# A change to a kernel

A Trainium2 kernel in raw Bass. Each change is traced through the code before it is run; then its result is given, and at the end why.

## The inputs

From the reference program:

~~~python
D_MODEL = 2048
BATCH = 1
SEQ = 128
DEPTH = 1
DEC_BATCH = 1
DEC_SEQ = 512
PAST_LEN = 256
GRID_W = 64
N_HEADS = 16
Q_LORA = 512
KV_LORA = 256
D_NOPE = 128
D_ROPE = 64
D_V = 128
ROPE_FREQS = D_ROPE // 4
ROPE_BASE = 10000.0
Q_BLOCK = 128
GM_WIDTH = 2048
GM_GROUPS = 8
GM_GC = GM_WIDTH // GM_GROUPS
CHUNK = 128
N_EXPERTS = 16
D_FF_EXPERT = D_MODEL // 2
EC_FACTOR = 2
IN_SPLITS = (Q_LORA, KV_LORA, D_ROPE, GM_WIDTH, GM_WIDTH, D_MODEL, D_MODEL)
IN_WIDTH = sum(IN_SPLITS)
EPS = 1e-6
kernel_name = "hybrid_mla_gmlp_ec_diffusion_step"
_drawn_inputs = setup_inputs
def setup_inputs(seed: int = 0) -> dict:
    key = jax.random.key(seed)
    ks = jax.random.split(key, 32)
    f = jnp.float32
    nrm = lambda k, shape, s: jax.random.normal(k, shape, f) * s
    L, D, H = DEPTH, D_MODEL, N_HEADS
    return {
        'x_prompt': nrm(ks[0], (BATCH, SEQ, D), 1.0),
        'x_sample': nrm(ks[1], (DEC_BATCH, DEC_SEQ, D), 1.0),
        'c': nrm(ks[2], (DEC_BATCH, D), 1.0),
        'cache_ckv': nrm(ks[3], (DEC_BATCH, L, PAST_LEN, KV_LORA), 1.0),
        'cache_krope': nrm(ks[4], (DEC_BATCH, L, PAST_LEN, D_ROPE), 1.0),
        'c_ctx': nrm(ks[5], (D,), 1.0),
        'g_attn': 1.0 + nrm(ks[6], (L, D), 0.02),
        'g_ffn': 1.0 + nrm(ks[7], (L, D), 0.02),
        'w_ada': nrm(ks[8], (L, D, 6 * D), 0.5 * D ** -0.5),
        'b_ada': nrm(ks[9], (L, 6 * D), 0.02),
        'w_in': nrm(ks[10], (L, D, IN_WIDTH), D ** -0.5),
        'g_qa': 1.0 + nrm(ks[11], (L, Q_LORA), 0.02),
        'w_qb': nrm(ks[12], (L, Q_LORA, H * (D_NOPE + D_ROPE)), Q_LORA ** -0.5),
        'g_kv': 1.0 + nrm(ks[13], (L, KV_LORA), 0.02),
        'w_uk': nrm(ks[14], (L, KV_LORA, H, D_NOPE), KV_LORA ** -0.5),
        'w_uv': nrm(ks[15], (L, KV_LORA, H, D_V), KV_LORA ** -0.5),
        'w_o_mla': nrm(ks[16], (L, H * D_V, D), (H * D_V) ** -0.5),
        'g_sgu': 1.0 + nrm(ks[17], (L, GM_WIDTH), 0.02),
        'w_s': nrm(ks[18], (L, GM_GROUPS, CHUNK, CHUNK), CHUNK ** -0.5),
        'b_s': 1.0 + nrm(ks[19], (L, GM_GROUPS, CHUNK), 0.02),
        'w_o_gm': nrm(ks[20], (L, GM_WIDTH, D), GM_WIDTH ** -0.5),
        'w_out': nrm(ks[21], (L, D, D), D ** -0.5),
        'w_router': nrm(ks[22], (L, D, N_EXPERTS), D ** -0.5),
        'w_e1': nrm(ks[23], (L, N_EXPERTS, D, D_FF_EXPERT), D ** -0.5),
        'w_e3': nrm(ks[24], (L, N_EXPERTS, D, D_FF_EXPERT), D ** -0.5),
        'w_e2': nrm(ks[25], (L, N_EXPERTS, D_FF_EXPERT, D), D_FF_EXPERT ** -0.5),
        'g_final': 1.0 + nrm(ks[26], (D,), 0.02),
    }
def setup_inputs(seed=0):
    import zlib
    import numpy as np
    out = dict(_drawn_inputs(seed))
    spreads = {}
    factors = {'cache_ckv': 8.0,
     'cache_krope': 8.0,
     'g_attn': 2.893,
     'g_ffn': 8.0,
     'g_qa': 8.0,
     'w_qb': 2.703,
     'g_kv': 2.708,
     'w_uk': 3.105,
     'g_sgu': 8.0,
     'b_s': 8.0,
     'g_final': 2.896}
    for name, (base, spread) in spreads.items():
        noise = np.random.default_rng([zlib.crc32(name.encode()), seed]).standard_normal(out[name].shape)
        drawn = base * np.exp(spread * noise) if base else spread * noise
        out[name] = __import__('jax').numpy.asarray(drawn.astype(out[name].dtype))
    for name, factor in factors.items():
        out[name] = (out[name] * factor).astype(out[name].dtype)
    return out
~~~

## The kernel

This version passes the check below. Parts that the changes do not touch are left out, as marked.

~~~python
from contextlib import ExitStack
import numpy as np
import concourse.bass as bass
from concourse import mybir
ALU = mybir.AluOpType
ACT = mybir.ActivationFunctionType
AX = mybir.AxisListType
F32 = mybir.dt.float32
F32R = mybir.dt.float32r
U32 = mybir.dt.uint32
P = 128
D = 2048
KT = D // P
N_CTX, N_LAT = 128, 512
N_TOK = N_CTX + N_LAT
TT = N_TOK // P
N_PAST = 256
Q_LORA, KV_LORA, D_ROPE = 512, 256, 64
HEADS, D_NOPE, D_V = 16, 128, 128
D_Q = D_NOPE + D_ROPE
ROPE_FREQS = D_ROPE // 4
# ... lines 22 to 24 left out
EXPERTS, D_FF = 16, D // 2
CAP_LAT, CAP_CTX = 2 * N_LAT // EXPERTS, 2 * N_CTX // EXPERTS
SLOTS = CAP_LAT + CAP_CTX
NC = 512
KG = 4
PIECE = KG * NC
EPS = 1e-6
KEYT = (N_TOK + N_PAST) // P
N_KEY = KEYT * P
# ... lines 34 to 41 left out
        self.hi, self.split, self.used = sem(f"{name}_hi"), sem(f"{name}_split"), sem(f"{name}_used")
# ... lines 43 to 46 left out
    def new(self, name, shape, dtype):
        size = 4 * int(np.prod(shape[1:]))
        t = self.nc.alloc_sbuf_tensor_at(name, list(shape), dtype, offset=self.at)
        self.at += (size + 31) // 32 * 32
        assert self.at <= SBUF_TO, (name, self.at)
        return t
def phase_semaphores(ctx, nc, M):
    made = []
    ctx.callback(lambda: M.finished.append(made))
    def sem(name):
        made.append(nc.alloc_semaphore(name))
        return made[-1]
    return sem
def clear_finished(nc, M):
    while M.finished:
        nc.clear_and_free_semaphores(M.finished.pop())
# ... lines 63 to 72 left out
def product(pe, out, x_hi, x_lo, w_hi, w_lo, first, last):
    pe.matmul(out, x_hi, w_hi, start=first, stop=False)
    pe.matmul(out, x_hi, w_lo, start=False, stop=False)
    return pe.matmul(out, x_lo, w_hi, start=False, stop=last)
# ... lines 77 to 81 left out
def dense_piece(pe, st, n, g, wslot, W, x_hi, x_lo, acc, acc_ready, acc_free, evacuated, width=NC):
# ... lines 83 to 99 left out
def phase_front(nc, M, I, W, O):
    m = Map(nc, M.phase_at)
    hT_at = m.at
    M.hT_hi = m.new("hT_hi", [P, KT, N_TOK], F32R)
    M.hT_lo = m.new("hT_lo", [P, KT, N_TOK], F32R)
    M.hT_end = m.at
    half = 4 * (KT // 2) * N_TOK
# ... lines 107 to 115 left out
    M.qk_at = m.at
# ... lines 117 to 133 left out
    M.qaT_hi, M.qaT_lo = (m.new(f"qaT_{h}", [P, KG, N_TOK], F32R) for h in ("hi", "lo"))
    m.at = kr_at
    M.krT_hi, M.krT_lo = (m.new(f"krT_{h}", [P, N_KEY], F32R) for h in ("hi", "lo"))
# ... lines 137 to 142 left out
    M.wv_at = m.at = kr_at + 2 * 4 * N_KEY
# ... lines 144 to 159 left out
    M.hw_raw = [part.new(f"hw_raw{n}", [P, split_width(n) + (0 if n else 2 * HW_V)], F32) for n in range(2)]
    M.hw_hi, M.hw_lo = (part.new(f"hw_{h}", [P, 2, HW_K + HW_N + HW_R], F32R) for h in ("hi", "lo"))
    first = Map(nc, M.phase_at)
    M.third_v = [first.new(f"v_{h}2", [P, KEYT, D_V], F32R) for h in ("hi", "lo")]
    M.ckvT_hi, M.ckvT_lo = (first.new(f"ckvT_{h}", [P, 2, N_KEY], F32R) for h in ("hi", "lo"))
    M.rope_table = Map(nc, W.hi_at + 8 * PIECE).new("rope_cols_sb", [P, 2, N_TOK], F32)
    M.hw_in, M.kv_in, M.tab_in = [M.pool_sem("hw_in0"), M.pool_sem("hw_in1")], M.pool_sem("kv_in"), M.pool_sem("tab_in")
    N_CH = 2 + 4 * D // NC
# ... lines 168 to 171 left out
    ADA2_AT = [n for n in range(2 * KG, KG * N_CH - KG) if n not in (2 * KG + 1, 2 * KG + 3)]
    ADA2_AT = sorted(ADA2_AT + [n for n in range(10 * KG, KG * N_CH) if n % KG == 3 and n != 55][:BLOCKS * KT - len(ADA2_AT)])
    assert len(ADA2_AT) == BLOCKS * KT
    with ExitStack() as ctx:
        sem = phase_semaphores(ctx, nc, M)
        ps = [ctx.enter_context(nc.psum_tensor(f"i_ps{b}", [P, NC], F32)) for b in range(8)]
        def n_stores(c):
            return min(max(c - GV, 0), 4) + max(c - GA, 0)
        ident0, ident_ok, pack_in, c_sil, c_zero, c_ok, one0, one_ok = (
            sem(n) for n in ("ident0", "ident_ok", "pack_in", "c_sil", "c_zero", "c_ok", "one0", "one_ok"))
        x_in = [sem(f"x_in{b}") for b in range(3)]
# ... lines 183 to 188 left out
        acc_ready, acc_free = sem("in_acc_ready"), sem("in_acc_free")
        b_landed, b_acc, b_sum, b_row = [sem("ada2_in0"), sem("ada2_in1")], sem("ada2_acc"), sem("ada2_sum"), sem("ada2_row")
        st_sem = [M.pool_sem(f"in_store{t}") for t in range(TT)]
        b_in, mod_out = M.pool_sem("i_b_in"), M.pool_sem("i_mod_out")
        consts, consts2, past_in = M.pool_sem("qk_consts"), M.pool_sem("gm_consts"), M.pool_sem("past_in")
        ctx_out, gv_in, back_in = M.pool_sem("ctx_out"), M.pool_sem("gv_in"), M.pool_sem("qk_back_in")
        q_out, kv_out = [M.pool_sem(f"q_out{b}") for b in range(3)], [M.pool_sem(f"kv_out{b}") for b in range(2)]
        g_out = [M.pool_sem(f"gm_out{t}") for t in range(TT)]
        M.front_stored = [(st_sem[t], 16 * n_stores(N_CH)) for t in range(TT)] + [(mod_out, 64 * BLOCKS)]
        q_sq, q_var, q_std, q_inv, q_hat, q_tr, q_hi, q_lo = (sem(f"q_{n}") for n in ("sq", "var", "std", "inv", "hat", "tr", "hi", "lo"))
        k_sq, k_var, k_std, k_inv, k_hat, k_tr, k_hi, k_lo = (sem(f"k_{n}") for n in ("sq", "var", "std", "inv", "hat", "tr", "hi", "lo"))
# ... lines 200 to 206 stand in the diff
            return t[:, n % 2, 0:KG * WIDTH[n // KG]]
        def wait_chunk(engine, c, t):
# ... lines 209 to 212 left out
        @block.sync
        def _(sp):
            def load_x(t):
                if t >= 3:
                    sp.wait_ge(x_tr, 4 * (t - 2))
                sp.dma_start(x_row[t % 3][:], x_tile(I, t)).then_inc(x_in[t % 3], 16)
            def load_ada(n):
                if n >= 4:
                    sp.wait_ge(a_used, n - 3)
                sp.dma_start(W.stage[:, n % 4, :], I["w_ada1"][n // A1, n % A1]).then_inc(a_in[n % 4], 16)
# ... lines 223 to 471 left out
        def _(dve):
            def scaled(t):
# ... lines 474 to 642 left out
                if GU <= c < GA and g == 2:
                    gv_norm(c - GU)
# ... lines 645 to 651 stand in the diff
                pe.wait_ge(x_hat, t + 1)
                for q in range(4):
# ... lines 654 to 769 left out
            for c in range(1, N_CH):
                for g in range(KG):
# ... lines 772 to 781 left out
                        if GU < c <= GA and g == 1:
                            gm_turn(c - GU - 1, t)
# ... lines 784 to 789 stand in the diff
    return HW_K + HW_N + (0 if n % 2 else HW_R)
def load_head(sp, M, I, n):
    sp.dma_start(M.hw_raw[n % 2][:], I["w_heads_b" if n % 2 else "w_heads_a"][n // 2]).then_inc(M.hw_in[n % 2], 16)
def phase_heads(nc, M, I, W):
    raw, part_hi, part_lo = M.hw_raw, M.hw_hi, M.hw_lo
# ... lines 795 to 806 left out
    M.x_raw_at = M.phase_at + 4 * (2 * KT + KG) * N_TOK
    M.x_raw = Map(nc, M.x_raw_at).new("xT_raw", [P, 2, KG, N_TOK], F32)
    M.proj_w_in, M.proj_x_in = [M.pool_sem(f"proj_w_in{b}") for b in range(4)], [M.pool_sem(f"proj_x_in{b}") for b in range(2)]
    M.x_hi, M.x_lo = (Map(nc, M.phase_at + 4 * h * KT * N_TOK).new(f"xT_{name}", [P, KT, N_TOK], F32R) for h, name in enumerate(("hi", "lo")))
    M.first_w_lo = Map(nc, M.phase_at + 4 * 2 * KT * N_TOK).new("w_first_lo", [P, PIECE], F32R)
    m = Map(nc, M.phase_at)
    ckvT_hi, ckvT_lo = M.ckvT_hi, M.ckvT_lo
    m.at += 3 * 4 * 2 * N_KEY
    two = lambda name, shape: [[m.new(f"{name}_{h}{b}", shape, F32R) for h in ("hi", "lo")] for b in range(2)]
    qn, kn, v = two("qn", [P, N_TOK]), two("kn", [P, N_KEY]), two("v", [P, KEYT, D_V])
# ... lines 817 to 824 left out
    LT = N_LAT // P
# ... lines 826 to 832 stand in the diff
        rot_part, rot_sum, e_hi, e_lo = sem("rot_part"), sem("rot_sum"), sem("part_hi"), sem("part_lo")
# ... lines 834 to 844 stand in the diff
            return t[:, b, 0:HW_K]
# ... lines 846 to 860 left out
        def own(n):
            return slice(D_ROPE * (n % 2), D_ROPE * (n % 2) + D_ROPE)
        def lat_scores(a, u):
            return pair[(0, 2, 3, 0)[u] if a == HEADS - 1 else 2 + u % 2][:, :, 0:HALF]
        def ctx_scores(a):
            return pair[0 if a == HEADS - 1 else 2][:, 0, HALF:HALF + P]
        def cols(u):
            return slice(2 * (u % 2), 2 * (u % 2) + 1)
        @block.sync
        def _(sp):
            def next_head(n):
                sp.wait_ge(w_lo, n - 1)
                if n % 2 == 0:
# ... lines 874 to 886 stand in the diff
                    for n in range(1, KG):
                        sp.dma_start(W.stage[:, n, :], I["w_o_gm"][0, n]).then_inc(M.proj_w_in[n], 16)
                sp.wait_ge(o_ev, a + 1)
# ... lines 890 to 895 stand in the diff
        def _(act):
            def weights(n):
# ... lines 898 to 904 stand in the diff
                act.wait_ge(raw_in[0], 16 * (j + 1))
                if j:
                    act.wait_ge(pv, 2 * j)
                act.activation(wv[0][:], v_raw(), ACT.Copy).then_inc(wv_hi, 1)
            def evac_qn(n):
                act.wait_ge(pq, n + 1)
                act.activation(qn[n % 2][0][:].rearrange("p (c n) -> p c n", c=2), pair[0][:, :, 0:N_TOK // 2], ACT.Copy).then_inc(e_hi, 1)
            def evac_qr(n):
# ... lines 913 to 919 stand in the diff
                for h in range(2):
                    dst, src = v_halves(n, h)
                    ins = act.activation(dst[0], src, ACT.Copy)
                ins.then_inc(e_hi, 1)
            def exp(a, u):
# ... lines 925 to 927 left out
                act.activation(prob[u % 2][:].rearrange("p (c n) -> p c n", c=2), lat_scores(a, u), ACT.Exp, bias=red[:, 1, cols(u)],
                               scale=SM_SCALE, accum_out=red[:, 2, cols(u)]).then_inc(exp_ok, 1)
            def turn_hi(a, u):
# ... lines 931 to 934 left out
                if u == 0:
                    if a >= 2:
                        act.wait_ge(o_done, a - 1)
                    act.activation(pTc[a % 2][0][:], ctx_scores(a), ACT.Copy)
                act.activation(pT[a % 2][0][:, :, bass.ts(u, P)].rearrange("p (c k) q -> p c k q", c=2),
                               lat_scores(a, u).rearrange("p c (k q) -> p c k q", q=P), ACT.Copy).then_inc(pt_hi, 1)
# ... lines 941 to 950 left out
            def x_hi(k):
# ... lines 952 to 959 left out
            for a in range(LAST):
# ... lines 961 to 976 left out
                turn_hi(a, 2)
# ... lines 978 to 983 stand in the diff
            evac_v(LAST)
            turn_hi(LAST, 0)
            act.wait_ge(M.proj_x_in[0], 16)
            x_hi(0)
            x_hi(1)
            exp(LAST, 2)
            turn_hi(LAST, 1)
            x_hi(2)
            x_hi(3)
            exp(LAST, 3)
            evac_o(LAST - 1)
# ... lines 995 to 1001 stand in the diff
            lo = lambda out, src, hi: dve.tensor_tensor(out, src, hi.bitcast(F32), ALU.subtract)
            def weights(n):
                b = n % 2
                dve.wait_ge(w_hi, n + 1)
                w = slice(0, split_width(n))
                lo(part_lo[:, b, w], raw[b][:, w], part_hi[:, b, w]).then_inc(w_lo, 1)
            def weights_v(j):
                dve.wait_ge(wv_hi, j + 1)
                lo(wv[1][:], v_raw(), wv[0][:]).then_inc(wv_lo, 1)
            def evac_qn(n):
                dve.wait_ge(e_hi, 4 * n + 1 if n else 2)
                lo(qn[n % 2][1][:].rearrange("p (c n) -> p c n", c=2), pair[0][:, :, 0:N_TOK // 2],
                   qn[n % 2][0][:].rearrange("p (c n) -> p c n", c=2)).then_inc(e_lo, 1)
            def rotate(j):
# ... lines 1016 to 1021 left out
                dve.tensor_tensor(dst[:, toks], pair[1][:, j % 2, 0:N_TOK // 2], table[:, 0, toks], ALU.mult).then_inc(rot_part, 1)
# ... lines 1023 to 1040 left out
            def top(a, u):
# ... lines 1042 to 1073 left out
            for a in range(LAST):
# ... lines 1075 to 1083 left out
                top(a, 1)
                turn_lo(a, 0)
                divide(a, 1)
                if a + 2 < HEADS:
                    rotate(a + 2)
                top(a, 2)
# ... lines 1090 to 1093 left out
                top(a, 3)
                turn_lo(a, 2)
# ... lines 1096 to 1101 stand in the diff
            divide(LAST, 0)
            divide(LAST, 1)
            evac_v(LAST)
            turn_lo(LAST, 0)
            top(LAST, 2)
            turn_lo(LAST, 1)
            divide(LAST, 2)
            top(LAST, 3)
# ... lines 1110 to 1123 stand in the diff
        def _(pe):
            def proj_q(n):
                b = n % 2
                pe.wait_ge(w_lo, n + 1)
                pe.wait_ge(e_lo, 4 * n - 1 if n else 1)
                for half in range(2):
                    ins = q_half(pair[0], half, q_part(part_hi, b), q_part(part_lo, b))
                ins.then_inc(pq, 1)
            def proj_rope(j):
                if j >= 2:
                    pe.wait_ge(w_lo, 2 * (j // 2) + 1)
                    pe.wait_ge(e_lo, 4 * (j - 1))
                q_half(pair[1], j % 2, rope_part(part_hi), rope_part(part_lo)).then_inc(pr, 1)
            def q_half(out, half, hi, lo):
                c = bass.ts(half, N_TOK // 2)
                for k in range(KG):
                    ins = product(pe, out[:, half, 0:N_TOK // 2], hi[:, k, :], lo[:, k, :], M.qaT_hi[:, k, c], M.qaT_lo[:, k, c],
                                  k == 0, k == KG - 1)
# ... lines 1142 to 1152 stand in the diff
                        ins = product(pe, pair[0][:, half, 0:N_KEY // 2], k_part(part_hi, b)[:, bass.ts(k, P)],
                                      k_part(part_lo, b)[:, bass.ts(k, P)], ckvT_hi[:, k, c], ckvT_lo[:, k, c],
                                      k == 0, k == 1)
                ins.then_inc(pk, 1)
            def proj_v(n):
                if n:
                    pe.wait_ge(rot_sum, min(n + 2, HEADS))
                if n >= 2:
                    pe.wait_ge(o_ev, n - 1)
                pe.wait_ge(wv_lo, n // 2 + 1)
                for i, t in enumerate(v_tiles(n)):
                    for k in range(2):
                        ins = product(pe, v_bank(n)[:, i // 2, bass.ts(i % 2, 2 * D_V)], ckvT_hi[:, k, bass.ts(t, P)], ckvT_lo[:, k, bass.ts(t, P)],
                                      wv[0][:, k, :], wv[1][:, k, :], k == 0, k == 1)
                ins.then_inc(pv, 1)
            def scores(a, u):
                b = a % 2
                if u == 0:
                    pe.wait_ge(e_lo, 4 * a + 3)
# ... lines 1172 to 1200 left out
            def mix(a):
                b = a % 2
                pe.wait_ge(e_lo, 4 * a + 8 if a + 1 < HEADS else 4 * a + 4)
                pe.wait_ge(pt_lo, tile(a, 3))
                pe.wait_ge(rot_sum, min(a + 4, HEADS))
# ... lines 1206 to 1209 left out
                ins.then_inc(o_done, 1)
            def mix_last():
                a, b = HEADS - 1, (HEADS - 1) % 2
                v_hi, v_lo = v[(a + 1) % 3]
                pe.wait_ge(e_lo, 4 * a + 4)
                pe.wait_ge(pt_lo, tile(a, 2))
                pe.wait_ge(o_ev, a)
                product(pe, pair[1][:, 1, 0:N_CTX], v_hi[:, 0, :], v_lo[:, 0, :], pTc[b][0][:], pTc[b][1][:], True, True)
                for q in (slice(0, N_LAT - P), slice(N_LAT - P, N_LAT)):
                    if q.start:
                        pe.wait_ge(pt_lo, tile(a, 3))
                    out = pair[1][:, 1, N_CTX:N_CTX + P] if q.start else pair[1][:, 0, q]
                    for k in range(LAT_KEYS // P):
# ... lines 1223 to 1229 stand in the diff
            proj_v(0)
            LAST = HEADS - 1
            for a in range(LAST):
# ... lines 1233 to 1238 left out
                if a + 2 < HEADS:
                    proj_rope(a + 2)
                proj_k(a + 1)
# ... lines 1242 to 1244 left out
                    mix(a - 1)
                scores(a, 3)
# ... lines 1247 to 1252 stand in the diff
            proj_v(LAST)
            turn(LAST, 0)
# ... lines 1255 to 1261 left out
def phase_projects(nc, M, I, W):
    m = Map(nc, M.phase_at)
    x_hi, x_lo = M.x_hi, M.x_lo
# ... lines 1265 to 1267 left out
    x_raw = M.x_raw
# ... lines 1269 to 1279 left out
    M.logitT = m.new("logitT", [P, N_TOK], F32)
    M.stats = m.new("r_stats", [P, 4, TT], F32)
    M.softmax = m.new("r_softmax", [P, 4, TT], F32)
    M.logits = m.new("logits", [P, TT, EXPERTS], F32)
    M.part_sum = m.new("part_sum", [P, EXPERTS], F32)
# ... lines 1285 to 1292 left out
    M.xg = [[wide(first_xg[:, i, t, :]) for t in range(TT)] for i in range(2)]
    M.xg.append([wide(third_xg[:, t, :] if t < 4 else more[:, t, :]) for t in range(TT)])
    M.xg.append([wide(last_xg[:, t, :]) for t in range(TT)])
    N_CH = D // NC
    GM, MLA, OUT = range(3)
    XT = {GM: M.obT, MLA: M.oaT, OUT: M.mT}
    WT = {GM: I["w_o_gm"], MLA: I["w_o_mla"], OUT: I["w_out"]}
    PER = KG * N_CH
# ... lines 1301 to 1311 stand in the diff
        turn_out = [M.pool_sem(f"proj_turn_out{b}") for b in range(2)]
        res, tr, tr_ev = sem("res"), sem("tr"), sem("tr_ev")
        w_r_in, shift_in, ones_ok = sem("w_router_in"), sem("shift2_in"), sem("ones_ok")
        gain_in, gain_ok, xg_ok, sq_ok = M.pool_sem("proj_gain_in"), sem("gain2_ok"), sem("xg_ok"), sem("sq_ok")
# ... lines 1316 to 1325 stand in the diff
            return N_CH * s + i
        def wait_acc(engine, s, i, t):
            if t < TT - 1:
                engine.wait_ge(acc_ready, (TT - 1) * chunk(s, i) + t + 1)
            else:
                engine.wait_ge(w_used, KG * (chunk(s, i) + 1))
        def wait_free_group(engine, s, g):
            if s:
                engine.wait_ge(w_used, PER * s - KG + g + 1)
        def x_at(s, g):
            return KG * s + g
        @block.sync
        def _(sp):
            def load_w(n):
                sp.wait_ge(w_split, n - 3)
                sp.dma_start(stage(n), WT[n // PER][(n % PER) // KG, n % KG]).then_inc(w_in[n % 4], 16)
            def load_x(s, g):
                if x_at(s, g) >= 2:
                    sp.wait_ge(x_l, x_at(s, g) - 1)
                if s == MLA and g == 0:
                    for b in range(2):
                        sp.wait_ge(M.o_out[b], 16 * (HEADS // 2))
                if s == OUT:
                    for b in range(2):
# ... lines 1350 to 1356 stand in the diff
                s, r = n // PER, n % PER
# ... lines 1358 to 1371 left out
            for q in range(4):
                sp.wait_ge(w_split, N_PIECES - 3 + q)
                sp.dma_start(W.stage[:, q, :], I["w_e1"][0, q]).then_inc(M.ew_landed[q], 16)
        @block.gpsimd
        def _(pool):
# ... lines 1377 to 1390 left out
                pool.dma_start(g_row, I["g_ffn"][:, bass.ts(i, NC)].to_broadcast((P, NC))).then_inc(gain_in, 16)
# ... lines 1392 to 1397 stand in the diff
            for t in range(TT - 1):
# ... lines 1399 to 1401 left out
            for j in range(4):
# ... lines 1403 to 1408 stand in the diff
                        n = TT * i + t
# ... lines 1410 to 1438 left out
        def _(act):
# ... lines 1440 to 1458 left out
            def last_hi():
                wait_free_group(act, OUT, KG - 1)
                for t in range(TT):
                    n = TT * (N_CH - 1) + t
                    act.wait_ge(tr, n + 1)
                    act.activation(x_hi[:, KT - KG:KT, bass.ts(t, P)], ps[5 + n % 2][:].rearrange("p (j n) -> p j n", j=KG), ACT.Copy).then_inc(x_h, 1)
# ... lines 1465 to 1471 left out
            def xg_turned(i, t):
# ... lines 1473 to 1477 left out
                    dst, src = wide(xg_T), ps[5]
# ... lines 1479 to 1485 stand in the diff
            for n in range(KG, N_PIECES):
# ... lines 1487 to 1506 left out
            act.activation(ones[:, 0:1], M.ident[:, 0:1], ACT.Sqrt)
# ... lines 1508 to 1514 stand in the diff
        def _(dve):
            sub = lambda out, src, hi: dve.tensor_tensor(out, src, hi.bitcast(F32), ALU.subtract)
            def weights(n):
                dve.wait_ge(w_h, n + 1)
                sub(W.lo[:, n % 2, :], stage(n), W.hi[:, n % 2, :]).then_inc(w_split, 1)
            def x_part(s, g):
                dve.wait_ge(x_h, x_at(s, g))
                sub(x_lo[:, KG * g:KG * g + KG, :], x_raw[:, g % 2], x_hi[:, KG * g:KG * g + KG, :]).then_inc(x_l, 1)
            def last_lo():
                for t in range(TT):
                    dve.wait_ge(x_h, 3 * KG - 2 + t + 1)
                    sub(x_lo[:, KT - KG:KT, bass.ts(t, P)], ps[5 + (TT * (N_CH - 1) + t) % 2][:].rearrange("p (j n) -> p j n", j=KG),
                        x_hi[:, KT - KG:KT, bass.ts(t, P)]).then_inc(x_l, 1)
            def gains(i):
                dve.wait_ge(gain_in, 48 * (i + 1))
                for r in range(2):
                    dve.scalar_tensor_tensor(gain[:, r, :], gain[:, r, :], 1.0, g_row, ALU.add, ALU.mult).then_inc(gain_ok, 1)
# ... lines 1532 to 1540 left out
            def shift_products():
# ... lines 1542 to 1544 left out
                for r in range(2):
                    dve.tensor_tensor(shift_w[:, :, r, :], w_rp[:], shift_c[:, r, :].rearrange("p (k e) -> p k e", e=1).to_broadcast((P, KT, EXPERTS)),
                                      ALU.mult).then_inc(shift_mul, 1)
            def last_added(t):
# ... lines 1549 to 1551 left out
                dve.tensor_tensor(M.logitT[:, bass.ts(t, P)], M.logitT[:, bass.ts(t, P)], ps[L_BANK[t]][:, 0:P], ALU.add).then_inc(logit_sum, 1)
            def logit_added(i):
# ... lines 1554 to 1556 left out
                for a, b, src in ((0, P, ps[6][:, 0:P]), (P, N_TOK, ps[7][:])):
                    if i:
                        ins = dve.tensor_tensor(M.logitT[:, a:b], M.logitT[:, a:b], src, ALU.add)
# ... lines 1560 to 1562 left out
            def row_stats():
                dve.wait_ge(sq_ok, TT * N_CH)
                dve.tensor_tensor(squares[:, 0:2, :], squares[:, 0:2, :], squares[:, 2:4, :], ALU.add).then_inc(sum2, 1)
# ... lines 1566 to 1572 stand in the diff
                dve.reciprocal(M.stats[:, 3, :], M.stats[:, 2, :]).then_inc(inv, 1)
                dve.wait_ge(inv, 1)
                dve.wait_ge(logit, TT * N_CH + 1)
                dve.tensor_tensor(M.logits[:], ps[0][:, 0:TT * EXPERTS].rearrange("p (t e) -> p t e", e=EXPERTS), by_tile(M.stats[:, 3, :]), ALU.mult).then_inc(scaled, 1)
# ... lines 1577 to 1584 stand in the diff
                if s == OUT:
                    dve.wait_ge(gate_in, 32 * (i + 1))
                for t in range(TT):
                    wait_acc(dve, s, i, t)
                    dve.wait_ge(side_in[t], 16 * (c + 1 if s == GM else 2 * c + 2 - N_CH if s == MLA else c + 1 + N_CH))
                    if s == OUT:
                        if i + t:
                            dve.wait_ge(res, TT * c + t)
                        dve.tensor_tensor(res_tmp, ps[t][:], gate[:, min(t, 1), :], ALU.mult).then_inc(acc_free, 1)
                        dve.wait_ge(acc_free, TT * c + t + 1)
                        dve.tensor_tensor(side[:, t, :], side[:, t, :], res_tmp, ALU.add).then_inc(res, 1)
# ... lines 1596 to 1599 left out
                    elif s == MLA:
                        dve.tensor_tensor(side[:, t, :], ps[t][:], side[:, t, :], ALU.mult).then_inc(acc_free, 1)
                        dve.wait_ge(acc_free, TT * c + t + 1)
                        dve.tensor_tensor(more[:, t, :], side[:, t, :], more[:, t, :], ALU.add).then_inc(res, 1)
                    else:
# ... lines 1605 to 1612 stand in the diff
            for n in range(KG, N_PIECES):
                weights(n)
# ... lines 1615 to 1647 left out
        @block.tensor
        def _(pe):
            def dense(n, t):
                s, i, g = n // PER, (n % PER) // KG, n % KG
                c = chunk(s, i)
                if t == 0:
                    pe.wait_ge(w_split, n + 1)
                    if i == 0 and n:
# ... lines 1656 to 1663 stand in the diff
                if t == TT - 1:
                    ins.then_inc(w_used, 1)
                elif g == KG - 1:
                    ins.then_inc(acc_ready, 1)
            def turn(i, t):
                n = TT * i + t
                pe.wait_ge(res, TT * chunk(MLA, i) + t + 1)
                if i == N_CH - 1:
                    if t >= 2:
                        pe.wait_ge(x_l, 3 * KG - 1 + t - 1)
# ... lines 1674 to 1750 left out
def phase_experts(nc, M, I, W, O):
    PB, NP = 8, 24
    N0 = 2 * PB
    SEL = 3 * EXPERTS
# ... lines 1755 to 1780 left out
    st, sm, logits = M.stats, M.softmax, M.logits
# ... lines 1782 to 1805 left out
    stage = lambda slot: W.stage[:, slot, :] if slot < 4 else more_stage[slot - 4][:]
# ... lines 1807 to 1809 left out
    with ExitStack() as ctx:
        sem = phase_semaphores(ctx, nc, M)
        pair = [ctx.enter_context(nc.psum_tensor(f"e_ps{b}", [P, 2, NC], F32)) for b in range(4)]
# ... lines 1813 to 1815 left out
        x_tr, x_hi, x_lo, sil_ok, hid_ok, h_tr, h_hi, h_lo, y_ev = (
            sem(f"e_{n}") for n in ("x_tr", "x_hi", "x_lo", "sil_ok", "hid_ok", "h_tr", "h_hi", "h_lo", "y_ev"))
        inv, ex, ex_inv, aff_ok, aff_tr, backs, picked, picks, pick_tr, pick_ok = (
# ... lines 1819 to 1825 left out
        block = ctx.enter_context(nc.Block(no_gpsimd_drain=True))
# ... lines 1827 to 2049 left out
        def _(dve):
            dve.sem_inc(s.split, NS)
            sub = lambda out, src, part: dve.tensor_tensor(out, src, part.bitcast(F32), ALU.subtract)
            def lo(n, j, i):
                slot = j % NS
                w = j % NW if i is None else (N0 + j) % NW
                piece_lo(dve, s, n, W.lo[:, w, :], stage(slot), W.hi[:, w, :])
# ... lines 2057 to 2075 left out
            def out(e, c, n_end):
# ... lines 2077 to 2080 left out
                half = lambda t: t[:, bass.ts(c, D // 2)].rearrange("p (c n) -> p c n", c=2)
# ... lines 2082 to 2133 left out
            lat, ctx, back = slice(0, EXPERTS), slice(EXPERTS, 2 * EXPERTS), slice(2 * EXPERTS, SEL)
# ... lines 2135 to 2238 left out
        def _(pe):
# ... lines 2240 to 2252 left out
            def up(n, q, w, out, t_hi=xT_hi, t_lo=xT_lo):
                pe.wait_ge(s.split, n + 1 + NS)
                for j in range(2):
                    k = 2 * q + j
                    for c in range(2):
                        cols = slice(j * D_FF + c * NC, j * D_FF + (c + 1) * NC)
# ... lines 2259 to 2266 left out
            def last_up(n, w):
                pe.wait_ge(s.split, n + 1 + NS)
                for c in range(2):
                    for j in range(2):
                        k = KT - 2 + j
                        cols = slice(j * D_FF + c * NC, j * D_FF + (c + 1) * NC)
# ... lines 2273 to 2280 left out
            def down(e, n, c, q, w):
# ... lines 2282 to 2284 left out
                for j in range(2):
                    k = 2 * q + j
                    for cc in range(2):
                        cols = slice(j * D // 2 + cc * NC, j * D // 2 + (cc + 1) * NC)
                        ins = product(pe, pair[2 + c][0:SLOTS, cc, :], hT_hi[:, k, :], hT_lo[:, k, :], W.hi[:, w, cols], W.lo[:, w, cols], k == 0, k == HK - 1)
                ins.then_inc(s.used, 1)
            def down_plain(c, q, j):
                pe.wait_ge(s.landed[j % NS], 16 * (N0 // NS + NP // NS * (LAST - 1) + j // NS + 1))
                for jj in range(2):
                    k = 2 * q + jj
                    for cc in range(2):
                        cols = slice(jj * D // 2 + cc * NC, jj * D // 2 + (cc + 1) * NC)
# ... lines 2297 to 2371 left out
def rope_angles():
    t = np.arange(N_LAT)
    inv = 1.0 / (10000.0 ** (np.arange(ROPE_FREQS, dtype=np.float32) / ROPE_FREQS))
    inv = inv.astype(np.float32)
    return np.stack([(t // 64).astype(np.float32)[:, None] * inv, (t % 64).astype(np.float32)[:, None] * inv], 1)
def constants():
# ... lines 2378 to 2384 left out
    return {"rope_rows": np.concatenate([cos, sin], 1),
# ... lines 2386 to 2392 stand in the diff
    M.pool_sem = lambda name: outer.enter_context(nc.semaphore(name))
    keep = Map(nc, SBUF_FROM)
    M.ident = keep.new("ident", [P, P], F32)
    M.c_st = keep.new("c_st", [P, KT, 32], F32)
    W.at = keep.at
    W.stage = keep.new("w_stage", [P, 4, PIECE], F32)
    W.hi_at = keep.at
    W.hi = keep.new("w_hi", [P, 3, PIECE], F32R)
    W.lo_at = keep.at
    W.lo = keep.new("w_lo", [P, 3, PIECE], F32R)
    M.phase_at = keep.at
    dram = lambda name, shape: nc.dram_tensor(name, shape, F32, kind="Internal").ap()
    M.mod = dram("mod", [2, 6 * D])
    M.acts = dram("acts", [N_TOK, 4 * D])
    M.oaT = dram("oaT", [D, N_TOK])
    M.ma = dram("ma", [N_TOK, D])
    M.mT = dram("mT", [D, N_TOK])
    M.xn = dram("xn", [N_TOK, D])
    M.h2 = dram("h2", [N_TOK, D + 16])
    M.obT = dram("obT", [D, N_TOK])
# ... lines 2413 to 2424 stand in the diff
def pieces(w, width):
# ... lines 2426 to 2434 left out
def front_inputs(c, c_ctx, g_attn, w_ada, b_ada):
# ... lines 2436 to 2442 left out
    cols = np.concatenate([cs, by_tile(b[0:D]), by_tile(b[D:2 * D]), by_tile(g)], 1)
# ... lines 2444 to 2460 left out
def kernel(**inputs):
# ... lines 2462 to 2464 left out
    arrays, I, O = {}, {}, {}
# ... lines 2466 to 2469 left out
    w_in = np.asarray(inputs["w_in"])[0]
# ... lines 2471 to 2474 left out
    for name, a in {**rest, **constants(), **front_inputs(**front), **mix_inputs(**mix), **head_weights(**own)}.items():
        a = np.ascontiguousarray(laid_out(name, np.asarray(a)))
        arrays[f"in_{name}"] = a
        I[name] = nc.dram_tensor(f"in_{name}", a.shape, mybir.dt.from_np(a.dtype), kind="ExternalInput").ap()
    for name, shape in _OUTS.items():
        O[name] = nc.dram_tensor(f"out_{name}", shape, F32, kind="ExternalOutput").ap()
# ... lines 2481 to 2483 left out
~~~

## The check

Each version is built for the chip and then run in the instruction-level simulator with its race detector on. The run must end, and the outputs must be finite and agree with the reference within bounds. A version can fail by a data race, a semaphore race, a deadlock, NaN or inf, wrong values, a read of memory that it has not written, or a refusal by the build. The simulator fills memory that was never written with NaN and refuses most reads of bytes that still belong to an earlier tile.

## Change 1, to the kernel above

~~~diff
--- before.py
+++ after.py
@@ -200,7 +200,8 @@
         rot_part, rot = sem("k_rot_part"), sem("k_rot")
         g_sq, g_sum, g_var, g_std, g_inv, g_hat, g_mm, g_mix, g_tr, g_ev = (
             sem(f"gm_{n}") for n in ("sq", "sum", "var", "std", "inv", "hat", "mm", "mix", "tr", "ev"))
-        hw_h = sem("hw_first_hi")
+        hw_h, hw_l = sem("hw_first_hi"), sem("hw_first_lo")
+        M.first_k = M.pool_sem("proj_first_k")
         clear_finished(nc, M)
         block = ctx.enter_context(nc.Block(no_gpsimd_drain=True))
         def w_piece(t, n):
@@ -645,7 +646,7 @@
             for n in range(2):
                 w = slice(0, split_width(n))
                 dve.wait_ge(hw_h, n + 1)
-                dve.tensor_tensor(M.hw_lo[:, n, w], M.hw_raw[n][:, w], M.hw_hi[:, n, w].bitcast(F32), ALU.subtract)
+                dve.tensor_tensor(M.hw_lo[:, n, w], M.hw_raw[n][:, w], M.hw_hi[:, n, w].bitcast(F32), ALU.subtract).then_inc(hw_l, 1)
         @block.tensor
         def _(pe):
             def turn(t):
@@ -784,6 +785,15 @@
                     for b in range(BLOCKS):
                         if ADA2_AT[KT * b + KT - 1] == KG * c + g:
                             sum_rows(b)
+            pe.wait_ge(hw_l, 1)
+            pe.wait_ge(M.kv_in, 32)
+            pe.wait_ge(acc_free, TT * (N_CH - 1) + 2)
+            for half in range(2):
+                for k in range(2):
+                    cols = slice(half * N_KEY // 2, (half + 1) * N_KEY // 2)
+                    ins = product(pe, ps[half][:, 0:N_KEY // 2], M.hw_hi[:, 0, bass.ts(k, P)], M.hw_lo[:, 0, bass.ts(k, P)],
+                                  M.ckvT_hi[:, k, cols], M.ckvT_lo[:, k, cols], k == 0, k == 1)
+            ins.then_inc(M.first_k, 1)
 HW_K, HW_V = 2 * D_NOPE, 2 * D_V
 HW_N, HW_R = KG * D_NOPE, KG * 2 * D_ROPE
 def split_width(n):
@@ -826,7 +836,7 @@
     HALF = LAT_KEYS // 2
     with ExitStack() as ctx:
         sem = phase_semaphores(ctx, nc, M)
-        pair = [ctx.enter_context(nc.psum_tensor(f"h_ps{b}", [P, 2, NC], F32)) for b in range(4)]
+        pair = M.pair
         raw_in = M.hw_in
         w_hi, w_lo = sem("hw_hi_done"), sem("hw_lo_done")
         pq, pr, pk, pv = (sem(f"proj_{n}") for n in ("q", "rope", "k", "v"))
@@ -834,11 +844,13 @@
         s_done, mx_ok, neg_ok, exp_ok, inv_ok, p_ok, t_done, pt_hi, pt_lo, o_done, o_ev = (
             sem(n) for n in ("s_done", "mx_ok", "neg_ok", "exp_ok", "inv_ok", "p_ok", "t_done", "pt_hi", "pt_lo", "o_done", "o_ev"))
         o_out, tab_in = [M.pool_sem("o_out0"), M.pool_sem("o_out1")], M.tab_in
-        first_x_hi, first_w_hi = sem("first_x_hi"), sem("first_w_hi")
-        M.o_out = o_out
-        kv_in, wv_hi, wv_lo = M.kv_in, sem("w_v_hi_done"), sem("w_v_lo_done")
+        first_x_hi, first_x_lo, cleared = sem("first_x_hi"), sem("first_x_lo"), sem("front_cleared")
+        M.o_out, M.o_done, M.o_ev = o_out, o_done, o_ev
+        wv_hi, wv_lo = sem("w_v_hi_done"), sem("w_v_lo_done")
         clear_finished(nc, M)
-        block = ctx.enter_context(nc.Block(no_gpsimd_drain=True))
+        proj = M.proj_sem = phase_semaphores(M.ctx, nc, M)
+        M.first_x_lo, M.proj_w_hi, M.proj_w_split, M.proj_x_l = first_x_lo, proj("proj_w_hi"), proj("proj_w_split"), proj("proj_x_lo")
+        block = M.block = M.ctx.enter_context(nc.Block(no_gpsimd_drain=True))
         def tile(a, u):
             return LT * a + u + 1
         def k_part(t, b):
@@ -874,13 +886,15 @@
                     sp.wait_ge(wv_lo, n // 2)
                 load_head(sp, M, I, n)
             next_head(2)
+            sp.wait_ge(cleared, 1)
             for a in range(HEADS):
                 if a + 3 < HEADS:
                     next_head(a + 3)
                 if a == HEADS - 3:
                     sp.wait_ge(pq, HEADS)
                     sp.wait_ge(pr, HEADS)
-                    sp.dma_start(M.x_raw[:, 0], M.obT.rearrange("(g j p) n -> g p j n", g=KG, j=KG)[0]).then_inc(M.proj_x_in[0], 16)
+                    for g in range(2):
+                        sp.dma_start(M.x_raw[:, g], M.obT.rearrange("(g j p) n -> g p j n", g=KG, j=KG)[g]).then_inc(M.proj_x_in[g], 16)
                 if a == HEADS - 2:
                     sp.wait_ge(pv, HEADS)
                     sp.dma_start(W.stage[:, 0, :], I["w_o_gm"][0, 0]).then_inc(M.proj_w_in[0], 16)
@@ -890,6 +904,7 @@
                 sp.dma_start(M.oaT[bass.ts(a, D_V), :], o_sb[a % 2][:]).then_inc(o_out[a % 2], 16)
         @block.gpsimd
         def _(pool):
+            pool.sem_inc(cleared, 1)
             for stored, n in M.front_stored:
                 pool.wait_ge(stored, n)
         @block.scalar
@@ -898,7 +913,8 @@
                 b = n % 2
                 act.wait_ge(raw_in[b], 16 * (n // 2 + 1))
                 if n >= 2:
-                    act.wait_ge(pk, n - 1)
+                    if n > 2:
+                        act.wait_ge(pk, n - 2)
                     act.wait_ge(pr, n)
                 act.activation(part_hi[:, b, 0:split_width(n)], raw[b][:, 0:split_width(n)], ACT.Copy).then_inc(w_hi, 1)
             def weights_v(j):
@@ -913,7 +929,7 @@
                 act.wait_ge(rot_sum, 2 * (n // 2) + 2)
                 act.activation(qr[n % 2][own(n), :], rot[n // 2 % 2][own(n), :], ACT.Copy).then_inc(e_hi, 1)
             def evac_kn(n):
-                act.wait_ge(pk, n + 1)
+                act.wait_ge(pk if n else M.first_k, n if n else 1)
                 act.activation(kn[n % 2][0][:].rearrange("p (c n) -> p c n", c=2), pair[0][:, :, 0:N_KEY // 2], ACT.Copy).then_inc(e_hi, 1)
             def evac_v(n):
                 act.wait_ge(pv, n + 1)
@@ -978,6 +994,7 @@
                 exp(a, 3)
                 if a + 2 < HEADS:
                     evac_v(a + 1)
+            act.wait_ge(cleared, 1)
             turn_hi(LAST - 1, 3)
             exp(LAST, 0)
             exp(LAST, 1)
@@ -995,7 +1012,7 @@
             turn_hi(LAST, 2)
             turn_hi(LAST, 3)
             act.wait_ge(M.proj_w_in[0], 16)
-            act.activation(W.hi[:, 0, :], W.stage[:, 0, :], ACT.Copy).then_inc(first_w_hi, 1)
+            act.activation(W.hi[:, 0, :], W.stage[:, 0, :], ACT.Copy).then_inc(M.proj_w_hi, 1)
             evac_o(LAST)
         @block.vector
         def _(dve):
@@ -1096,6 +1113,7 @@
                 divide(a, 3)
                 if a + 2 < HEADS:
                     evac_v(a + 1)
+            dve.wait_ge(cleared, 1)
             top(LAST, 0)
             turn_lo(LAST - 1, 3)
             top(LAST, 1)
@@ -1110,14 +1128,14 @@
             divide(LAST, 3)
             def x_lo(k):
                 dve.wait_ge(first_x_hi, k + 1)
-                lo(M.x_lo[:, k, :], M.x_raw[:, 0, k, :], M.x_hi[:, k, :])
+                lo(M.x_lo[:, k, :], M.x_raw[:, 0, k, :], M.x_hi[:, k, :]).then_inc(first_x_lo if k < KG - 1 else M.proj_x_l, 1)
             x_lo(0)
             turn_lo(LAST, 2)
             turn_lo(LAST, 3)
             x_lo(1)
             dve.wait_ge(o_done, HEADS - 1)
-            dve.wait_ge(first_w_hi, 1)
-            lo(M.first_w_lo[:], W.stage[:, 0, :], W.hi[:, 0, :])
+            dve.wait_ge(M.proj_w_hi, 1)
+            lo(M.first_w_lo[:], W.stage[:, 0, :], W.hi[:, 0, :]).then_inc(M.proj_w_split, 1)
             x_lo(2)
             x_lo(3)
         @block.tensor
@@ -1142,11 +1160,7 @@
                 return ins
             def proj_k(n):
                 b = n % 2
-                if n:
-                    pe.wait_ge(e_lo, 4 * n + 1)
-                else:
-                    pe.wait_ge(w_lo, 1)
-                    pe.wait_ge(kv_in, 32)
+                pe.wait_ge(e_lo, 4 * n + 1)
                 for half in range(2):
                     for k in range(2):
                         c = slice(half * N_KEY // 2, (half + 1) * N_KEY // 2)
@@ -1223,7 +1237,7 @@
                         ins = product(pe, out, v_hi[:, k + 1, :], v_lo[:, k + 1, :], pT[b][0][:, k, q], pT[b][1][:, k, q],
                                       k == 0, k == LAT_KEYS // P - 1)
                     ins.then_inc(o_done, 1)
-            proj_k(0)
+            pe.wait_ge(w_lo, 1)
             proj_rope(0)
             proj_rope(1)
             proj_q(0)
@@ -1247,6 +1261,7 @@
                 turn(a, 2)
                 if a + 2 < HEADS:
                     proj_v(a + 1)
+            pe.wait_ge(cleared, 1)
             scores(LAST, 0)
             turn(LAST - 1, 3)
             scores(LAST, 1)
@@ -1301,11 +1316,10 @@
     N_PIECES = 3 * PER
     M.ew_landed = [M.pool_sem(f"ew_landed{n}") for n in range(8)]
     with ExitStack() as ctx:
-        new = phase_semaphores(ctx, nc, M)
-        sem = lambda n: new(f"proj_{n}")
-        ps = [ctx.enter_context(nc.psum_tensor(f"p_ps{b}", [P, NC], F32)) for b in range(8)]
-        w_in, w_h, w_split, w_used = M.proj_w_in, sem("w_hi"), sem("w_split"), sem("w_used")
-        x_in, x_h, x_l = M.proj_x_in, sem("x_hi"), sem("x_lo")
+        sem = lambda n: M.proj_sem(f"proj_{n}")
+        ps = [M.pair[b // 2][:, b % 2, :] for b in range(8)]
+        w_in, w_h, w_split, w_used = M.proj_w_in, M.proj_w_hi, M.proj_w_split, sem("w_used")
+        x_in, x_h, x_l = M.proj_x_in, sem("x_hi"), M.proj_x_l
         acc_ready, acc_free = sem("acc_ready"), sem("acc_free")
         side_in = [M.pool_sem(f"proj_side_in{t}") for t in range(TT)]
         gate_in, stored = M.pool_sem("proj_gate_in"), [M.pool_sem(f"proj_stored{t}") for t in range(TT)]
@@ -1316,10 +1330,9 @@
         xg_tr, xg_ev, logit, logit_sum = sem("xg_tr"), sem("xg_ev"), sem("logit"), sem("logit_sum")
         shift_mul, shift_sum, shift_ok = sem("shift_mul"), sem("shift_sum"), sem("shift_ok")
         part_zero, part_ok = sem("part_sum_zero"), sem("part_sum_ok")
-        sum2, var, std, inv, scaled, top = (sem(f"r_{n}") for n in ("sum2", "var", "std", "inv", "scaled", "top"))
+        sum2, std, inv, scaled = (sem(f"r_{n}") for n in ("sum2", "std", "inv", "scaled"))
         M.xn_stored, M.h2_stored = stored, [M.pool_sem(f"proj_h2_stored{i}") for i in range(D // NC)]
-        clear_finished(nc, M)
-        block = ctx.enter_context(nc.Block(no_gpsimd_drain=True))
+        block = M.block
         stage = lambda n: W.stage[:, n % 4, :]
         L_BANK = (6, 7, 5, 6, 7)
         def chunk(s, i):
@@ -1350,7 +1363,7 @@
                         sp.wait_ge(turn_out[b], 16 * ((TT * (g + 1) + 1 - b) // 2))
                 src = XT[s].rearrange("(g j p) n -> g p j n", g=KG, j=KG)[g]
                 sp.dma_start(x_raw[:, g % 2], src).then_inc(x_in[g % 2], 16)
-            for g in range(1, KG):
+            for g in range(2, KG):
                 load_x(GM, g)
             for n in range(KG, N_PIECES):
                 load_w(n)
@@ -1392,6 +1405,7 @@
             def store_row(i, t):
                 pool.wait_ge(xg_ok, TT * i + t + 1)
                 pool.dma_start(M.h2[bass.ts(t, P), bass.ts(i, NC)].rearrange("p (j n) -> p j n", j=KG), M.xg[i][t]).then_inc(M.h2_stored[i], 16)
+            pool.wait_ge(M.o_done, HEADS + 1)
             pool.memset(ones[:], 1.0).then_inc(ones_ok, 1)
             load(GM, 0, TT - 1)
             pool.wait_ge(w_used, 1)
@@ -1403,6 +1417,8 @@
                 pool.tensor_copy(M.part_sum[32 * j:32 * j + EXPERTS, :], M.ident[32 * j:32 * j + EXPERTS, 32 * j:32 * j + EXPERTS]).then_inc(part_ok, 1)
             for c in range(3 * N_CH):
                 s, i = c // N_CH, c % N_CH
+                if c == N_CH:
+                    clear_finished(nc, M)
                 for t in range(TT):
                     pool.wait_ge(res, TT * c + t + 1)
                     if s == MLA and i < N_CH - 1:
@@ -1479,7 +1495,6 @@
                 else:
                     dst, src = by_j(last_T, t), ps[t]
                 act.activation(dst, wide(src[:]), ACT.Copy).then_inc(xg_ev, 1)
-            act.sem_inc(w_h, 1)
             for g in range(1, KG):
                 weights(g)
                 x_part(GM, g)
@@ -1508,7 +1523,7 @@
             for t in range(TT):
                 square(N_CH - 1, t)
                 xg_turned(N_CH - 1, t)
-            act.wait_ge(var, 1)
+            act.wait_ge(sum2, 3)
             act.activation(M.stats[:, 2, :], M.stats[:, 1, :], ACT.Sqrt).then_inc(std, 1)
             act.activation(ones[:, 1:2], M.ident[:, 0:1], ACT.Exp)
         @block.vector
@@ -1566,7 +1581,7 @@
                 dve.wait_ge(sum2, 1)
                 dve.tensor_tensor(M.stats[:, 0, :], squares[:, 0, :], squares[:, 1, :], ALU.add).then_inc(sum2, 1)
                 dve.wait_ge(sum2, 2)
-                dve.tensor_scalar(M.stats[:, 1, :], M.stats[:, 0, :], 1.0 / D, EPS, ALU.mult, ALU.add).then_inc(var, 1)
+                dve.tensor_scalar(M.stats[:, 1, :], M.stats[:, 0, :], 1.0 / D, EPS, ALU.mult, ALU.add).then_inc(sum2, 1)
             def softmax_begun():
                 by_tile = lambda c: c.rearrange("p (t e) -> p t e", e=1).to_broadcast((P, TT, EXPERTS))
                 dve.wait_ge(std, 1)
@@ -1577,8 +1592,8 @@
                 dve.wait_ge(scaled, 1)
                 dve.tensor_tensor(M.logits[:], M.logits[:], shift_logit[:], ALU.add).then_inc(scaled, 1)
                 dve.wait_ge(scaled, 2)
-                dve.tensor_reduce(M.softmax[:, 0, :], M.logits[:], AX.X, ALU.max).then_inc(top, 1)
-                dve.wait_ge(top, 1)
+                dve.tensor_reduce(M.softmax[:, 0, :], M.logits[:], AX.X, ALU.max).then_inc(scaled, 1)
+                dve.wait_ge(scaled, 3)
                 dve.tensor_tensor(M.logits[:], M.logits[:], by_tile(M.softmax[:, 0, :]), ALU.subtract)
             def combine(s, i):
                 c = chunk(s, i)
@@ -1605,8 +1620,6 @@
                         dve.tensor_tensor(side[:, t, :], ps[t][:], side[:, t, :], ALU.mult).then_inc(acc_free, 1)
                         dve.wait_ge(acc_free, TT * c + t + 1)
                         dve.sem_inc(res, 1)
-            dve.sem_inc(w_split, 1)
-            dve.sem_inc(x_l, 1)
             for g in range(1, KG):
                 weights(g)
                 x_part(GM, g)
@@ -1656,8 +1669,12 @@
                         pe.wait_ge(x_l, x_at(s, g) + 1 if (s, g) != (OUT, KG - 1) else 3 * KG - 1 + TT)
                 if g == 0 and c:
                     pe.wait_ge(acc_free, TT * (c - 1) + t + 1)
+                if n == 0 and t == 2:
+                    pe.wait_ge(M.o_ev, HEADS)
                 for j in range(KG):
                     k = KG * g + j
+                    if n == 0 and t == 0:
+                        pe.wait_ge(*((M.first_x_lo, j + 1) if j < KG - 1 else (x_l, 1)))
                     w_lo = W.lo[:, n % 2, :] if n else M.first_w_lo[:]
                     ins = product(pe, ps[t][:], x_hi[:, k, bass.ts(t, P)], x_lo[:, k, bass.ts(t, P)],
                                   W.hi[:, n % 2, bass.ts(j, NC)], w_lo[:, bass.ts(j, NC)], k == 0, k == KT - 1)
@@ -2386,7 +2403,7 @@
             "rope_cols": np.concatenate([cos, cos, turned, turned], 1).reshape(N_TOK, 2, P).transpose(2, 1, 0).reshape(P, 2 * N_TOK)}
 def halves_first(a):
     return a.reshape(*a.shape[:-1], 2, 2, ROPE_FREQS).swapaxes(-2, -3).reshape(a.shape)
-def build(nc, I, O, phases=99):
+def build(nc, I, O):
     outer = ExitStack()
     M, W = Names(), Names()
     M.finished = []
@@ -2413,12 +2430,13 @@
     rounded = lambda name, shape: nc.dram_tensor(name, shape, F32R, kind="Internal").ap()
     M.qaT_hi_d, M.qaT_lo_d = (rounded(f"qaT_{h}_d", [TT, P, KG * P]) for h in ("hi", "lo"))
     M.kvT_hi_d, M.kvT_lo_d = (rounded(f"kvT_{h}_d", [P, 3, N_KEY]) for h in ("hi", "lo"))
-    todo = [lambda: phase_front(nc, M, I, W, O),
-            lambda: phase_heads(nc, M, I, W),
-            lambda: phase_projects(nc, M, I, W),
-            lambda: phase_experts(nc, M, I, W, O)]
-    for phase in todo[:phases]:
-        phase()
+    phase_front(nc, M, I, W, O)
+    with ExitStack() as ctx:
+        M.pair = [ctx.enter_context(nc.psum_tensor(f"h_ps{b}", [P, 2, NC], F32)) for b in range(4)]
+        M.ctx = ctx
+        phase_heads(nc, M, I, W)
+        phase_projects(nc, M, I, W)
+    phase_experts(nc, M, I, W, O)
     clear_finished(nc, M)
     nc.all_engine_barrier()
     outer.close()
~~~

### Trace

1. The hunks in order.
- Front semaphores: `hw_l` and pool semaphore `M.first_k`.
- Front DVE: the `hw_lo` split now increments `hw_l`.
- Front PE tail: head 0's K product into `ps[0]` and `ps[1]`, incrementing `first_k`.
- Heads setup: `pair = M.pair`, with `cleared`, `first_x_lo` and the project semaphores `proj_*`. The block now lives in `M.ctx`.
- Heads SP: waits for `cleared` and loads both `x_raw` slots. Pool increments `cleared`.
- Heads ACT: the `pk` counts shift by one, and the first weight increments `proj_w_hi`. Heads DVE increments `first_x_lo`, `proj_x_l` and `proj_w_split`.
- Heads PE: `proj_k(0)` is gone.
- Projects: same block and banks. The seeding `sem_inc`s are removed, `load_x` starts at 2, and Pool waits for `o_done`. Pool clears semaphores at `c == N_CH`. `var` and `top` fold into `sum2` and `scaled`. PE gains waits for `o_ev`, `first_x_lo` and `x_l`.
- Build: heads and projects share one `ctx`.

2. K product operands. PE waits `hw_l` 1. DVE increments that after `wait_ge(hw_h, 1)`, so both `hw_hi` and `hw_lo` slot 0 exist. `kv_in` 32 covers the two `ckvT` halves. Could that load be issued only in the heads block, which would hang PE? The heads SP program starts with `next_head(2)`, and its printed lines issue only head, x, weight and output DMAs. The K load therefore likely belongs to the front. The front's issuing lines are left out.

3. Banks of the K product. Each half is 448 fp32 = 1792 bytes, within a 2048-byte bank. `acc_free` must reach `TT*(N_CH-1)+2`, which is tiles 0 and 1 of the last chunk, in banks 0 and 1. The other tiles are in banks 2 to 4. Each half runs six matmuls, and the first has `start` at k = 0. That clears only its own bank's bits, as the Trainium skill's PSUM page states. The two halves use different banks.

4. The result is then read as `pair[0][:, :, 0:448]`. `i_ps0` and `i_ps1` are released, and `h_ps0` is the first two-bank tensor allocated afterwards, so it covers banks 0 and 1. Nothing writes them before ACT's `evac_kn(0)`. `proj_rope` writes `pair[1]`, and `proj_q(0)` waits `e_lo` 1. Can a read under the new name be refused? The bytes were written by matmuls, so they are not NaN. These are raw tensors at fixed banks. Whether the simulator ties ownership to the name is not shown, so this stays the one open risk.

5. `pk` counts. `proj_k(1)` now makes `pk` 1. `evac_kn(1)` waits `pk` 1, and `evac_kn(15)` waits 15, the final value. `weights(3)` waits `pk` 1, which is `proj_k(1)`, the last K reader of slot 1. `weights(2)` waits only `pr` 2. Its K reader ran on PE in the front, earlier in PE's program than those rope products, and the PSUM/TensorE pages say matmuls complete in program order. DVE's `evac_kn(0)` follows ACT's through `e_hi`. The new `pe.wait_ge(w_lo, 1)` keeps the wait that `proj_k(0)` carried.

6. Semaphore reuse. The front's semaphores are cleared and freed before `proj_*` are allocated, so a number may repeat while the clear is pending. Pool increments `cleared` after its clear. ACT waits for it before `turn_hi(LAST-1, 3)`, DVE before `top(LAST, 0)`, PE before `scores(LAST, 0)` and SP at its start. The first `proj_w_hi`, `proj_x_l` and `proj_w_split` increments all come later. Heads semaphores were allocated before the free, so they do not repeat cleared numbers.

7. `x_raw` is at `phase_at + 92160`, with 10240 bytes per slot. Slot 1 is 102400 to 112640. Is it still in use at head 13? SP first waits `pq` and `pr` 16, the last readers of `qaT`, whose two parts are also 10240 bytes each. The exact addresses of `qaT` and `krT` are left out. `proj_x_in[1]` receives 16 once, and `load_x(GM, 1)` is gone, so its later counts are unchanged.

8. Seeding counts. The activation into `W.hi[:, 0]` makes `w_h` 1, the subtract makes `w_split` 1, and `x_lo(3)` makes `x_l` 1. The three removed `sem_inc`s gave the same values. `load_w(4)` waits `w_split` 1, so stage 0 has been read. `load_x(GM, 2)` waits `x_l` 1, so `x_raw` slot 0 has been read.

9. The removed barrier on PE. `dense(0, 0)` writes bank 0. `mix_last` waited `pt_lo` for tile 3, so DVE and ACT have left `pair[0]`. Tile 2 starts bank 2 in `pair[1]`, which `evac_o(LAST)` reads; `pe.wait_ge(M.o_ev, HEADS)` closes it, and tile 3 follows. Tile 4 is bank 4, in `pair[2]`, whose transposes were evacuated earlier. For x, j = 0, 1, 2 wait `first_x_lo` 1, 2, 3, and j = 3 waits `x_l` 1. DVE incremented each after ACT's `first_x_hi`.

10. The removed barrier on SBUF. ACT's `weights(1)` follows its own `evac_o(LAST)`. DVE's `W.lo` slot 1 waits `w_h` 2, hence ACT past `o_done`. Pool's first memset and loads wait `o_done` 17: fifteen mixes plus two increments in `mix_last`. SP passed `o_ev` 16 and then `x_l` 1. Do the side loads hit live bytes such as `o_sb`? The output DMAs were already awaited only by `M.o_out`, so the old barrier did not protect `o_sb` from them. The remaining map is left out.

11. Clear at `c == N_CH`. Heads' list was appended when its stack closed, and `proj`'s list is appended only when `M.ctx` closes, so only heads semaphores go. Pool has waited `res` 20. That needs DVE past chunk 3, fed by `load_w` DMAs that SP issues after its last `o_ev` wait, and PE past n = 0. Every wait and increment on heads' semaphores precedes it.

12. Small merges. `sum2` goes 1, 2, 3 in a chain of waits, and ACT waits 3. `scaled` goes 1, 2, 3 the same way.

13. Forecast. No certain failure appears. The riskiest new access is `evac_kn(0)` reading banks 0 and 1 as `h_ps0`, closed on order by `M.first_k`. For the overlapped phase it is the writing of bank 2, closed by the `o_ev` wait. Left-out address maps and the naming question leave some doubt, but a pass is the likelier result.

Verdict before the run: it passes the check (chance of passing: 69 in 100).

### Result

The version read memory that it had not written, or went out of bounds.

~~~text
RuntimeError: Attempt to read data for psum tensor h_ps0 (id: 9) accessed memory that's potentially conflicting with
  - i_ps0 (line 177, 
~~~

## Trying a fix

Step 4 left the naming question open, and the run answers it. The message, cut after `line 177, `, reports a read of `h_ps0` that meets bytes of `i_ps0`; line 177 belongs to `i_ps0`, the front's allocation. The change's K product writes `ps[half]`, hence `i_ps0` and `i_ps1`. The front then releases them, and `M.pair` is allocated over the same banks. `evac_kn(0)`, after `M.first_k`, reads `pair[0][:, :, 0:N_KEY // 2]` before any write as `h_ps0`. Removing `proj_k(0)` took away that write. The product needs one tensor for writer and reader, allocated before the front. Bank views of `M.pair`, as `phase_projects` already uses, supply it and keep the early product.

~~~diff
--- before.py
+++ after.py
@@ -175,5 +175,5 @@
     with ExitStack() as ctx:
         sem = phase_semaphores(ctx, nc, M)
-        ps = [ctx.enter_context(nc.psum_tensor(f"i_ps{b}", [P, NC], F32)) for b in range(8)]
+        ps = [M.pair[b // 2][:, b % 2, :] for b in range(8)]
         def n_stores(c):
             return min(max(c - GV, 0), 4) + max(c - GA, 0)
@@ -2431,8 +2431,8 @@
     M.qaT_hi_d, M.qaT_lo_d = (rounded(f"qaT_{h}_d", [TT, P, KG * P]) for h in ("hi", "lo"))
     M.kvT_hi_d, M.kvT_lo_d = (rounded(f"kvT_{h}_d", [P, 3, N_KEY]) for h in ("hi", "lo"))
-    phase_front(nc, M, I, W, O)
     with ExitStack() as ctx:
         M.pair = [ctx.enter_context(nc.psum_tensor(f"h_ps{b}", [P, 2, NC], F32)) for b in range(4)]
         M.ctx = ctx
+        phase_front(nc, M, I, W, O)
         phase_heads(nc, M, I, W)
         phase_projects(nc, M, I, W)
~~~

The K product now writes both halves of `h_ps0`, and `evac_kn(0)` reads that same tensor after `M.first_k`. The four pairs fill exactly the eight banks that the `i_ps` tensors filled, and remain allocated through the projects. The new risk is a left-out front line that needs a tensor handle instead of a view. A fault in the overlapped heads and projects could still have been hidden by this early stop. A pass remains likelier. Chance of passing: 79 in 100.

The patched version passed the check.

The pass confirms that the left-out front lines accept views of `M.pair`, and that no further fault that the check reports lay behind the early stop. The patch only quiets the ownership check: as far as the printed lines show, the same matmuls, banks and semaphores remain (the patched version was not run on a chip). It keeps the early product and the overlap, and adds no wait. The printed code shows no second place to mend.

## Why change 1 failed

The rule that decides the case is the check's own: most reads of bytes that still belong to an earlier tile are refused. Order does not matter to it, and `first_k` does order the read after the write. Before the change, `proj_k(0)` protected these lines, because it wrote the banks through `pair[0]` before they were read. On a chip the banks would hold the matmul results, by the code's order (not run on a chip).

The trace in hindsight. Step 4 reached the exact place but left the deciding question open: "Whether the simulator ties ownership to the name is not shown". The section on the check does state the rule: the simulator "refuses most reads of bytes that still belong to an earlier tile". With `proj_k(0)` removed, the printed code showed no write through `pair[0]` before the read. That was enough for a firm forecast of a refused read, and the patched version, which changed only the allocation, passed.

Step 13 named this read as the riskiest access and called it "closed on order by `M.first_k`". It kept the naming question only as "some doubt" and wrongly judged a pass the likelier result. A semaphore orders the accesses; it does not pass the bytes to another tensor. Step 4's remark that the bytes are not NaN answered only the other half of the rule, memory never written.

To carry over. When a change moves a write into an earlier phase but leaves its read in a later one, check that writer and reader use the same allocated tensor, because under this check a semaphore and an equal address do not, for most reads, carry a value from an earlier tensor to a later one over the same bytes.
